# A change to a kernel

A Trainium2 kernel in Tile. Each change is traced through the code before it is run; then its result is given, and at the end why.

## The inputs

From the reference program:

~~~python
D_MODEL = 1024
BATCH = 1
SEQ = 512
DEPTH = 1
CHUNK = 64
Q_BLOCK = 128
TOKEN_BLOCK = 128
EPS = 1e-6
SB_HEADS = 8
SB_HEAD_DIM = 64
SB_WIDTH = SB_HEADS * SB_HEAD_DIM
MLA_HEADS = 8
MLA_NOPE_DIM = 64
MLA_ROPE_DIM = 32
MLA_QK_DIM = MLA_NOPE_DIM + MLA_ROPE_DIM
MLA_V_DIM = 64
MLA_Q_RANK = 384
MLA_KV_RANK = 256
MLA_WIDTH = MLA_HEADS * MLA_V_DIM
ROPE_THETA = 10000.0
MIX_WIDTH = SB_WIDTH + MLA_WIDTH
IN_SPLITS = (SB_WIDTH, 2 * SB_WIDTH, 3 * SB_WIDTH,
             3 * SB_WIDTH + MLA_Q_RANK,
             3 * SB_WIDTH + MLA_Q_RANK + MLA_KV_RANK)
IN_PROJ_WIDTH = 3 * SB_WIDTH + MLA_Q_RANK + MLA_KV_RANK + MLA_ROPE_DIM
PEER_HEADS = 8
PEER_N_KEYS = 128
PEER_N_EXPERTS = PEER_N_KEYS * PEER_N_KEYS
PEER_KEY_DIM = 256
PEER_HALF_DIM = PEER_KEY_DIM // 2
PEER_TOPK = 16
kernel_name = "hybrid_stickbreak_mla_peer_block"
_drawn_inputs = setup_inputs
def setup_inputs(seed: int = 0) -> dict:
    key = jax.random.key(seed)
    ks = jax.random.split(key, 20)
    f32 = jnp.float32
    def w(k_, shape, fan_in):
        return jax.random.normal(k_, shape, f32) * (fan_in ** -0.5)
    def gain(k_, shape):
        return 1.0 + 0.02 * jax.random.normal(k_, shape, f32)
    x = jax.random.normal(ks[0], (BATCH, SEQ, D_MODEL), f32)
    offset = jax.random.randint(ks[1], (BATCH, 1), 0, 1024, dtype=jnp.int32)
    positions = (offset + jnp.arange(SEQ, dtype=jnp.int32)[None, :]).astype(jnp.int32)
    return {
        "x": x,
        "positions": positions,
        "attn_norm": gain(ks[2], (DEPTH, D_MODEL)),
        "w_in": w(ks[3], (DEPTH, D_MODEL, IN_PROJ_WIDTH), D_MODEL),
        "cq_norm": gain(ks[4], (DEPTH, MLA_Q_RANK)),
        "w_uq": w(ks[5], (DEPTH, MLA_Q_RANK, MLA_HEADS * MLA_QK_DIM), MLA_Q_RANK),
        "ckv_norm": gain(ks[6], (DEPTH, MLA_KV_RANK)),
        "w_ukv": w(ks[7], (DEPTH, MLA_KV_RANK, MLA_HEADS * (MLA_NOPE_DIM + MLA_V_DIM)), MLA_KV_RANK),
        "q_norm": gain(ks[8], (DEPTH, MLA_QK_DIM)),
        "k_norm": gain(ks[9], (DEPTH, MLA_QK_DIM)),
        "sb_out_norm": gain(ks[10], (DEPTH, SB_WIDTH)),
        "mla_out_norm": gain(ks[11], (DEPTH, MLA_WIDTH)),
        "w_o": w(ks[12], (DEPTH, MIX_WIDTH, D_MODEL), MIX_WIDTH),
        "ffn_norm": gain(ks[13], (DEPTH, D_MODEL)),
        "peer_w_q": w(ks[14], (DEPTH, D_MODEL, PEER_HEADS * PEER_KEY_DIM), D_MODEL),
        "peer_sub_keys": w(ks[15], (DEPTH, 2, PEER_HEADS, PEER_N_KEYS, PEER_HALF_DIM), PEER_HALF_DIM),
        "peer_u": w(ks[16], (DEPTH, PEER_N_EXPERTS, D_MODEL), D_MODEL),
        "peer_v": w(ks[17], (DEPTH, PEER_N_EXPERTS, D_MODEL), D_MODEL),
    }
def setup_inputs(seed=0):
    import zlib
    import numpy as np
    out = dict(_drawn_inputs(seed))
    spreads = {}
    factors = {'attn_norm': 2.757,
     'cq_norm': 5.894,
     'ckv_norm': 3.828,
     'q_norm': 5.18,
     'k_norm': 5.21,
     'sb_out_norm': 5.402,
     'mla_out_norm': 5.436,
     'ffn_norm': 8.0,
     'peer_w_q': 5.32,
     'peer_sub_keys': 5.305,
     'peer_u': 5.844,
     'peer_v': 5.285}
    for name, (base, spread) in spreads.items():
        noise = np.random.default_rng([zlib.crc32(name.encode()), seed]).standard_normal(out[name].shape)
        drawn = base * np.exp(spread * noise) if base else spread * noise
        out[name] = __import__('jax').numpy.asarray(drawn.astype(out[name].dtype))
    for name, factor in factors.items():
        out[name] = (out[name] * factor).astype(out[name].dtype)
    return out
~~~

## The kernel

This version passes the check below. Parts that the changes do not touch are left out, as marked.

~~~python
import math
from contextlib import ExitStack
import numpy as np
import concourse.bacc as _bacc
import concourse.bass as bass
import concourse.tile as tile
from concourse import mybir
from concourse._compat import with_exitstack
from concourse.bass_utils import run_bass_kernel_spmd
F32 = mybir.dt.float32
F32R = mybir.dt.float32r
BF16 = mybir.dt.bfloat16
F16 = mybir.dt.float16
I32 = mybir.dt.int32
U32 = mybir.dt.uint32
AF = mybir.ActivationFunctionType
OP = mybir.AluOpType
AX = mybir.AxisListType
PS = bass.MemoryType.PSUM
P = 128
S = 512
D = 1024
KD = D // P
H = 8
NB = S // P
EPS = 1e-6
BIG = 1.0e30
NEG = -3.0e38
NKEY = 128
TOPK = 16
SLOTS = H * TOPK
TD = 384
GB = TD // P
GRP = 4
NG = NKEY // GRP
TB = 32
NTB = TD // TB
EQ = 8
LOC = {0: (0, 0), 1: (1, 0), 3: (1, 384), 2: (2, 0)}
BANKS = {"po": "o", "pl": "o", "pt": "t", "pm": "t", "y0": "x", "y1": "x", "y2": "x", "x0": "x", "x1": "x", "x2": "x"}
NBUF = {"o": 1, "t": 2, "x": 2}
CHUNKS = ((0, 512, (0,)), (1, 512, (1, 3)), (2, 256, (2,)))
LAG = 3
AHEAD = 100
GAHEAD = 300
MNB = 1
WB = 4
NW = 3
NR = 3
BEFORE = 76
STASH = 72
SCB = 4
EM0 = "ss0 lh0".split()
EM = "lm0 ss0 lh1 lo-1 sw0 lw0 so0".split()
ZB = 2
ORD0 = "x0 x1 x2 w1 x3 x4 x5 x6 x7 t".split()
ORD1 = "h0 wg0 l0 wg1 h1 wm0 l1 h2 wm1 l2 h3 l3 wh1 h4 wl1 l4 s0 h5 l5 s1 h6 l6 s2 h7 l7 s3 s4 s5 s6 s7".split()
WARM = 13
POOLQ = (1, 1)
POOLU = range(0, 32)
RATE = (0.5, 1.6, 1.05, 1.05, 0.5)
SEGS = ((0, 2, 16, 0), (2, 2, 8, 32), (4, 4, 4, 48), (8, 8, 2, 64))
NCAND = 80
GSCALE = 2.0 ** 15
QS = ((0, 5), (5, 8))
TWO_PI = 2.0 * math.pi
C1 = 6.28125
C2 = 0.0019350051879882812
C3 = TWO_PI - C1 - C2
MAGIC = 12582912.0
@with_exitstack
def hybrid_block(ctx: ExitStack, tc: tile.TileContext, A, out, out2, dbg=None, stop=None):
    nc = tc.nc
    dbg = dbg or {}
    def dump(name, ap):
        if name in dbg:
            nc.sync.dma_start(dbg[name], ap)
    def pool(stack, name, bufs=1, **kw):
        return stack.enter_context(tc.tile_pool(name=name, bufs=bufs, reuse_waits="tile", **kw))
    def copy_act(o, i, scale=1.0):
        return nc.scalar.activation(o, i, AF.Copy, scale=scale)
    keep = tc.keep_in_program_order
    def split(hi, lo, src, eng=None, fixed=False):
        a = copy_act(hi, src)
        if eng is nc.gpsimd:
            n = src.shape[-1] // 2
            for k in (slice(0, n), slice(n, 2 * n)):
                eng.tensor_sub(lo[:, k], src[:, k], hi[:, k].bitcast(F32))
            return
        b = nc.vector.tensor_sub(lo, src, hi.bitcast(F32))
        if fixed:
            keep(a)
            keep(b)
    def mm3(ps, wh, wl, xh, xl, start, stop):
        nc.tensor.matmul(ps, wh, xh, start=start, stop=False)
        nc.tensor.matmul(ps, wh, xl, start=False, stop=False)
        nc.tensor.matmul(ps, wl, xh, start=False, stop=stop)
    def wloader(ws, cap, nw=2, nr=3):
        def raw_load(src, n, name):
            raw = ws.tile([P, cap], F32, name=f"{name}_r", tag="wr", bufs=nr)[:, 0:n]
            nc.sync.dma_start(raw, src)
            return raw
        def wload(src, n, m, name, eng=None, fixed=False):
            with tc.high_priority(offset=AHEAD):
                return wload_(src, n, m, name, eng, fixed)
        def wload_(src, n, m, name, eng, fixed):
            return wsplit(raw_load(src, n * m, name), n, m, name, eng, fixed)
        def wparts(n, m, name):
            return [ws.tile([P, cap], F32R, name=f"{name}_{t}", tag=f"w{t}", bufs=nw)[:, 0:n * m] for t in "hl"]
        def wsplit(raw, n, m, name, eng=None, fixed=False):
            hi, lo = wparts(n, m, name)
            split(hi, lo, raw, eng, fixed)
            return wm3d((hi, lo), m)
        def wm3d(w, m):
            return [t.rearrange("p (n m) -> p n m", m=m) for t in w]
        return wload, raw_load, wparts, wm3d
    def ssum(acc, x, k):
        if k == 0:
            nc.gpsimd.tensor_copy(acc, x)
        else:
            nc.gpsimd.tensor_add(acc, acc, x)
    def rsqrt(pl, ps, n, tag, shape, into=None, fixed=False):
        v = pl.tile(shape, F32, name=f"rv_{tag}", tag=f"rv{shape[-1]}", bufs=1)
        nc.vector.tensor_scalar(v, ps, 1.0 / n, EPS, op0=OP.mult, op1=OP.add)
        r = (into or pl).tile(shape, F32, name=f"rr_{tag}", tag=f"rr_{tag}", bufs=1)
        a = nc.scalar.activation(r, v, AF.Ln)
        if fixed:
            keep(a)
        nc.scalar.activation(r, r, AF.Exp, scale=-0.5)
        nc.vector.scalar_tensor_tensor(v, v, -0.5, r, op0=OP.mult, op1=OP.mult)
        nc.vector.tensor_mul(v, v, r)
        nc.vector.scalar_tensor_tensor(r, v, 1.5, r, op0=OP.add, op1=OP.mult)
        return r
    cp = pool(ctx, "const")
    at = ctx.enter_context(ExitStack())
    ac = pool(at, "attc")
    def const(shape, dt, name, pl=ac):
        return pl.tile(shape, dt, name=name)
    gains = const([P, 31], F32, "gains", cp)
    g_attn, g_ffn = gains[:, 0:8], gains[:, 8:16]
    g_cq, g_ckv = gains[:, 16:19], gains[:, 19:21]
    g_sb, g_mla = gains[:, 21:25], gains[:, 25:29]
    g_q, g_k = gains[0:96, 29:30], gains[0:96, 30:31]
    ident = const([P, P], F32, "ident", cp)
    identb = const([P, P], BF16, "identb")
    ones = const([P, P], F32, "ones", cp)
    ntri = const([P, P], F32R, "ntri")
    causal = const([P, P], BF16, "causal")
    nones = const([P, P], F32R, "nones")
    nc.vector.memset(ones, 1.0)
    nc.gpsimd.affine_select(ident, ones, pattern=[[-1, P]], compare_op=OP.is_equal, fill=0.0,
                            base=0, channel_multiplier=1)
    def tables(tp, rows, posi):
        posf = tp.tile([P, NB], F32, name="posf")
        keep(nc.vector.tensor_copy(posf, posi))
        ang = tp.tile([P, NB, 16], F32, name="ang")
        rk = tp.tile([P, NB, 16], F32, name="rk")
        keep(nc.vector.tensor_mul(ang, posf[:, :, None].to_broadcast([P, NB, 16]),
                                  rows[:, None, 0:16].to_broadcast([P, NB, 16])))
        keep(nc.vector.tensor_scalar(rk, ang, 1.0 / TWO_PI, MAGIC, op0=OP.mult, op1=OP.add))
        keep(nc.vector.tensor_scalar(rk, rk, -MAGIC, None, op0=OP.add))
        for c in (C1, C2, C3):
            keep(nc.vector.scalar_tensor_tensor(ang, rk, -c, ang, op0=OP.mult, op1=OP.add))
        keep(nc.vector.tensor_scalar(ang, ang, math.pi, -math.pi, op0=OP.min, op1=OP.max))
        sin = tp.tile([P, NB, 16], F32, name="sin")
        cos = tp.tile([P, NB, 16], F32, name="cos")
        nsin = tp.tile([P, NB, 16], F32, name="nsin")
        hpi = tp.tile([P, 1], F32, name="hpi")
        nc.vector.memset(hpi, math.pi / 2)
        keep(nc.vector.scalar_tensor_tensor(cos, ang, -1.0, ang, op0=OP.mult, op1=OP.max))
        keep(nc.scalar.activation(sin, ang, AF.Sin))
        keep(nc.scalar.activation(cos, cos, AF.Sin, scale=-1.0, bias=hpi))
        def finish():
            keep(nc.scalar.preload_act_table_set("natural_log_exp_and_others"))
            products(tp, rows, sin, cos, nsin)
        return finish
    def products(tp, rows, sin, cos, nsin):
        nc.vector.tensor_scalar(nsin, sin, -1.0, None, op0=OP.mult)
        for tab, o in ((tabq, 16), (tabk, 48)):
            for half in range(2):
                hs = slice(16 * half, 16 * half + 16)
                g1 = rows[:, None, o + 16 * half:o + 16 * half + 16].to_broadcast([P, NB, 16])
                g2 = rows[:, None, o + 16 - 16 * half:o + 32 - 16 * half].to_broadcast([P, NB, 16])
                nc.vector.tensor_mul(tab[:, 0, :, hs], cos, g1)
                nc.vector.tensor_mul(tab[:, 1, :, hs], nsin if half == 0 else sin, g2)
        tri = tp.tile([P, P], F32, name="tri")
        nc.gpsimd.affine_select(tri, ones, pattern=[[-1, P]], compare_op=OP.is_ge, fill=0.0,
                                base=0, channel_multiplier=1)
        nc.vector.tensor_copy(identb, ident)
        nc.vector.tensor_scalar(ntri, tri, -1.0, None, op0=OP.mult)
        nc.vector.tensor_scalar(causal, tri, -BIG, None, op0=OP.mult)
        nc.vector.tensor_scalar(nones, ones, -1.0, None, op0=OP.mult)
    ap_ = pool(at, "stick")
    sbv = ap_.tile([P, NB, S], F32, name="sbv")
    sbq_h = ap_.tile([P, 4, S], F32R, name="sbq_h")
    sbq_l = ap_.tile([P, 4, S], F32R, name="sbq_l")
    sbk_h = ap_.tile([P, 4, S], F32R, name="sbk_h")
    sbk_l = ap_.tile([P, 4, S], F32R, name="sbk_l")
    def halves(h):
        par = h % 2
        return slice(64 * par, 64 * par + 64), slice(64 - 64 * par, 128 - 64 * par)
    la = at.enter_context(ExitStack())
    lp = pool(la, "latent")
    tabq = lp.tile([P, 2, NB, 32], F32, name="tabq")
    tabk = lp.tile([P, 2, NB, 32], F32, name="tabk")
    kp = lp.tile([P, NB, 32], F32, name="kp")
    kr = lp.tile([P, NB, 32], F32, name="kr")
    skp = lp.tile([P, NB], F32, name="skp")
# ... lines 209 to 211 left out
    with ExitStack() as pr:
        pp = pool(pr, "proj", side="right")
        ws = pool(pr, "wstream", side="right")
        wload, raw_load, wparts, wm3d = wloader(ws, KD * P)
        hh = pp.tile([P, KD, S], F32R, name="hh")
        hl = pp.tile([P, KD, S], F32R, name="hl")
        xs = [lp.tile([P, 4, S], F32, name=f"xs{j}", tag=f"xs{j}") for j in range(2)]
        xs = [xs[kk // 4][:, kk % 4] for kk in range(KD)]
        rows = pp.tile([P, 80], F32, name="rows")
        posi = pp.tile([P, NB], I32, name="posi")
        raws = {}
        with tc.high_priority(offset=5 * AHEAD):
            raws[0] = ws.tile([P, KD * P], F32, name="wm0_r", tag="wr", bufs=3)
            nc.scalar.dma_start(gains, A["gains"])
            for half in range(2):
                nc.scalar.dma_start(raws[0][:, 512 * half:512 * half + 512], A["wm"][0][:, 4 * half:4 * half + 4])
            for step in ORD0:
                if step == "t":
                    nc.sync.dma_start(posi, A["pos"])
                    nc.sync.dma_start(rows, A["rows"].to_broadcast([P, 80]))
                elif step[0] == "w":
                    raws[int(step[1])] = raw_load(A["wm"][int(step[1])], KD * P, f"wm{step[1]}")
                else:
                    nc.sync.dma_start(xs[int(step[1])], A["xT"][:, int(step[1])])
        psq = pz.tile([P, S], F32, name="psq", tag="z0")
        sqs = pp.tile([P, S], F32, name="sqs", tag="sqs", bufs=1)
        idle = pp.tile([P, S], BF16, name="idle")
        nc.gpsimd.memset(idle, 0.0)
        warm = pz.tile([P, S], F32, name="warm", tag="z2")
        for k in range(WARM):
            nc.tensor.matmul(warm, idle[:, 0:P], idle, start=True, stop=True)
        wm = {0: wparts(KD, P, "wm0")}
        for step in ORD1:
            what, k = step[:-1], int(step[-1])
            half = slice(512 * k, 512 * k + 512)
            if what == "h":
                keep(copy_act(hh[:, k], xs[k], scale=g_attn[:, k:k + 1]))
            elif what == "l":
                keep(nc.vector.scalar_tensor_tensor(hl[:, k], xs[k], g_attn[:, k:k + 1], hh[:, k].bitcast(F32),
                                                    op0=OP.mult, op1=OP.subtract))
            elif what == "wg":
                keep(copy_act(wm[0][0][:, half], raws[0][:, half]))
            elif what == "wm":
                keep(nc.vector.tensor_sub(wm[0][1][:, half], raws[0][:, half], wm[0][0][:, half].bitcast(F32)))
            elif what == "s":
                sq = pp.tile([P, S], F32, name="sq", tag="sq", bufs=2)
                keep(nc.scalar.activation(sq, xs[k], AF.Square))
                ssum(sqs, sq, k)
            elif what == "wh":
                wm[k] = wparts(KD, P, f"wm{k}")
                keep(copy_act(wm[k][0], raws[k]))
            else:
                keep(nc.vector.tensor_sub(wm[k][1], raws[k], wm[k][0].bitcast(F32)))
        wm = {k: wm3d(w, P) for k, w in wm.items()}
        def project(w, name):
            ps = pm.tile([P, S], F32, name=f"ps_{name}", tag="mm")
            for kk in range(KD):
                mm3(ps, w[0][:, kk], w[1][:, kk], hh[:, kk], hl[:, kk], kk == 0, kk == KD - 1)
            return ps
        def lowrank_raw(pss, name):
            n = len(pss)
            raw = pp.tile([P, n, S], F32, name=f"{name}_raw")
            sqs = pp.tile([P, S], F32, name=f"sqs{name}")
            for m in range(n):
                nc.vector.tensor_mul(raw[:, m], pss[m], rs)
                sq = pp.tile([P, S], F32, name="sq", tag="sq", bufs=2)
                nc.scalar.activation(sq, raw[:, m], AF.Square)
                ssum(sqs, sq, m)
            return raw, sqs
        def lowrank(raw, sqs, n, width, gain, name):
            pv = pz.tile([P, S], F32, name=f"{name}_v", tag="z2")
            nc.tensor.matmul(pv, ones, sqs, start=True, stop=True)
            r = rsqrt(pp, pv, width, name, [P, S])
            hi = lp.tile([P, n, S], F32R, name=f"{name}_h")
            lo = lp.tile([P, n, S], F32R, name=f"{name}_l")
            for m in range(n):
                nc.vector.scalar_tensor_tensor(raw[:, m], raw[:, m], gain[:, m:m + 1], r, op0=OP.mult, op1=OP.mult)
                split(hi[:, m], lo[:, m], raw[:, m])
            return hi, lo
        pss = [project(wm[m] if m in wm else wload(A["wm"][m], KD, P, f"wm{m}"), f"c{m}") for m in range(3)]
        tables(pp, rows, posi)()
        nc.tensor.matmul(psq, ones, sqs, start=True, stop=True)
        rs = rsqrt(pp, psq, D, "x", [P, S])
        cq = lowrank_raw(pss, "cq")
        pss = [project(wload(A["wm"][m], KD, P, f"wm{m}"), f"c{m}") for m in (3, 4)]
        ptr = pz.tile([P, S], F32, name="ptr", tag="z1")
        for b in range(NB):
            nc.tensor.transpose(ptr[:, b * P:(b + 1) * P], rs[:, b * P:(b + 1) * P], ident)
        rcol = pp.tile([P, NB], F32, name="rcol")
        nc.vector.tensor_copy(rcol, ptr[:, ::P])
        ckv = lowrank_raw(pss, "ckv")
        with ExitStack() as wv_:
            vp = pool(wv_, "wv", bufs=4)
            for j in range(2):
                js = slice(272 * j, 272 * j + 272)
                pv = [pm.tile([P, 272], F32, name=f"pv{b}{j}", tag="mm") for b in range(NB)]
                for kk in range(KD):
                    wvh = vp.tile([P, 272], F32R, name=f"wvh{j}{kk}", tag="wvh")
                    wvl = vp.tile([P, 272], F32R, name=f"wvl{j}{kk}", tag="wvl")
                    split(wvh, wvl, raw_load(A["wv"][:, kk, js], 272, f"wv{j}{kk}"))
                    st, sp = kk == 0, kk == KD - 1
                    if (j, kk) == (0, 1):
# ... lines 314 to 321 left out
                for b in range(NB):
                    if j == 0:
                        copy_act(sbv[:, b, 0:272], pv[b], scale=rcol[:, b:b + 1])
                    else:
                        copy_act(sbv[:, b, 272:512], pv[b][:, 0:240], scale=rcol[:, b:b + 1])
                        copy_act(kp[:, b], pv[b][:, 240:272], scale=rcol[:, b:b + 1])
        dump("sbv", sbv)
        w2 = la.enter_context(ExitStack())
        w2p = pool(w2, "w2")
        wqh = w2p.tile([P, 3, 768], F32R, name="wqh")
        wql = w2p.tile([P, 3, 768], F32R, name="wql")
        wkh = lp.tile([P, 2, 1024], F32R, name="wkh", tag="xs0")
        wkl = lp.tile([P, 2, 1024], F32R, name="wkl", tag="xs1")
        for m in range(8):
            ps = project(wload(A["wqk"][m], KD, P, f"wqk{m}"), f"qk{m}")
            t = pp.tile([P, S], F32, name="qkt", tag="qkt", bufs=2)
            if m % 2 == 0:
                nc.vector.scalar_tensor_tensor(t, ps, 0.125, rs, op0=OP.mult, op1=OP.mult)
                split(sbq_h[:, m // 2], sbq_l[:, m // 2], t)
            else:
                nc.vector.tensor_mul(t, ps, rs)
                split(sbk_h[:, m // 2], sbk_l[:, m // 2], t)
            if m < 3:
                split(wqh[:, m], wql[:, m], raw_load(A["wuq"][:, m], 768, f"wuq{m}"))
            elif m < 5:
                split(wkh[:, m - 3], wkl[:, m - 3], raw_load(A["wukv"][:, m - 3], 1024, f"wukv{m}"))
    om = ctx.enter_context(ExitStack())
    op_ = pool(om, "mixed", side="right")
    mixh = [op_.tile([P, 4, S], F32R, name=f"mixh{j}") for j in range(2)]
    mixl = [op_.tile([P, 4, S], F32R, name=f"mixl{j}") for j in range(2)]
    osq = [op_.tile([P, S], F32, name=f"osq{j}") for j in range(2)]
    rs_ = [None, None]
    wo, pairs = {}, {}
    def mixed(j, m, fixed=False):
        pt = pairs[j]
        hi, lo, gm = mixh[j][:, m], mixl[j][:, m], (g_sb, g_mla)[j][:, m:m + 1]
        a = copy_act(hi, pt, scale=gm)
        b = nc.vector.scalar_tensor_tensor(lo, pt, gm, hi.bitcast(F32), op0=OP.mult, op1=OP.subtract)
        if fixed:
            keep(a)
            keep(b)
    ml = at.enter_context(ExitStack())
    mp = pool(ml, "heads", side="right")
    qn = mp.tile([P, NB, H, 96], F32, name="qn")
    kn = mp.tile([P, NB, H, 96], F32, name="kn")
    vm = mp.tile([P, NB, H, 64], F32, name="vm")
    def rotate(pl, dst, src, tab, shape, nm, eng=nc.vector):
        u = pl.tile(shape, F32, name=f"ru{nm}", tag=f"ru{len(shape)}", bufs=2)
        w = pl.tile(shape, F32, name=f"rw{nm}", tag=f"rw{len(shape)}", bufs=2)
        half = shape[:-1] + [16]
        eng.tensor_mul(w[..., 0:16], src[..., 16:32], tab[1][..., 0:16].to_broadcast(half))
        eng.tensor_mul(w[..., 16:32], src[..., 0:16], tab[1][..., 16:32].to_broadcast(half))
        eng.tensor_mul(u, src, tab[0].to_broadcast(shape))
        eng.tensor_add(dst, u, w)
    def mmz(z, o, lhsT, rhs, start=False):
        nc.tensor.matmul(z[:, o:o + rhs.shape[-1]], lhsT, rhs, start=start, stop=False, skip_group_check=True)
    st_, stacks = {}, {}
    def stack_tiles(pl, k):
        t = [pl.tile([P, S], F32R, name=f"{nm}{k}") for nm in ("k2", "q2", "q0")]
        nc.gpsimd.memset(t[2][halves(k + 1)[0]].bitcast(F32), 0.0)
        return t
    def stack(h, t):
        own, other = halves(h)
        m = h // 2
        for k, rows, src in ((0, own, sbk_h), (0, other, sbk_l), (1, own, sbq_h), (1, other, sbq_h), (2, own, sbq_l)):
            nc.sync.dma_start(t[k][rows].bitcast(F32), src[own, m].bitcast(F32))
        stacks[h] = t
    def stick_scores(h, pl, tp):
        k2, q2, q0 = stacks.pop(h)
        z = [pz.tile([P, S], F32, name=f"z{h}{c}", tag=f"z{c}") for c in range(3)]
        sh, sl = {}, {}
        for c, cn, sbs in CHUNKS:
            for sb in sbs:
# ... lines 395 to 397 left out
                mmz(z[c], o, k2[:, ks], q0[:, t0:])
                mmz(z[c], o, identb, causal)
            w = tp.tile([P, S], F32, name=f"w{h}{c}", tag="w", bufs=WB if h else 1)[:, 0:cn]
            sh[c] = pl.tile([P, cn], F32R, name=f"sh{h}{c}", tag=f"sh{c}", bufs=1)
            sl[c] = pl.tile([P, cn], F32R, name=f"sl{h}{c}", tag=f"sl{c}", bufs=1)
# ... lines 403 to 405 left out
            nc.vector.scalar_tensor_tensor(w, z[c][:, 0:cn], 0.0, w, op0=OP.max, op1=OP.add)
            split(sh[c], sl[c], w)
        st_[h] = (z, sh, sl)
    early = pool(ml, "early", side="right")
    stk = [stack_tiles(early, 0)]
    stack(0, stk[0])
    with ExitStack() as pr:
        pp = pool(pr, "headt", side="right")
        sq = pp.tile([P, NB, 32], F32, name="sqp")
        nc.scalar.activation(sq, kp, AF.Square)
        nc.vector.reduce_sum(skp, sq, axis=AX.X)
        rotate(pp, kr, kp, (tabk[:, 0], tabk[:, 1]), [P, NB, 32], "k")
        for b in range(NB):
            if b == ZB and "ss0" in EM0:
                stick_scores(0, early, early)
            bs = slice(b * P, (b + 1) * P)
            pq = [pm.tile([P, 96 * (h1 - h0)], F32, name=f"pq{b}{h0}", tag="mm") for h0, h1 in QS]
            for m in range(3):
                for j, (h0, h1) in enumerate(QS):
                    js = slice(96 * h0, 96 * h1)
                    nc.tensor.matmul(pq[j], cq[0][:, m, bs], wqh[:, m, js], start=(m == 0), stop=False)
                    nc.tensor.matmul(pq[j], cq[1][:, m, bs], wqh[:, m, js], start=False, stop=False)
                    nc.tensor.matmul(pq[j], cq[0][:, m, bs], wql[:, m, js], start=False, stop=(m == 2))
            pk = [pm.tile([P, S], F32, name=f"pk{b}{j}", tag="mm") for j in range(2)]
# ... lines 430 to 435 left out
            sq = pp.tile([P, H, 96], F32, name="sqq", tag="sqq", bufs=2)
            for j, (h0, h1) in enumerate(QS):
                nc.scalar.activation(sq[:, h0:h1], pq[j].rearrange("p (h d) -> p h d", d=96), AF.Square)
            sk = pp.tile([P, H, 64], F32, name="sqk", tag="sqk", bufs=2)
            pkk = pk[0].rearrange("p (h d) -> p h d", d=64)
            nc.scalar.activation(sk, pkk, AF.Square)
            ss = pp.tile([P, 2 * H], F32, name="ss", tag="ss", bufs=2)
            nc.vector.reduce_sum(ss[:, 0:H], sq, axis=AX.X)
            nc.vector.reduce_sum(ss[:, H:], sk, axis=AX.X)
            nc.vector.tensor_scalar(ss[:, H:], ss[:, H:], skp[:, b:b + 1], None, op0=OP.add)
            r = rsqrt(pp, ss, 96, f"qk{b}", [P, 2 * H])
            last = b == NB - 1
            eng = nc.vector if last else nc.gpsimd
            for j, (h0, h1) in enumerate(QS):
                nc.vector.tensor_mul(qn[:, b, h0:h1], pq[j].rearrange("p (h d) -> p h d", d=96),
                                     r[:, h0:h1, None].to_broadcast([P, h1 - h0, 96]))
            rotate(pp, qn[:, b, :, 64:96], qn[:, b, :, 64:96], (tabq[:, 0, b, None], tabq[:, 1, b, None]),
                   [P, H, 32], f"q{b}", eng)
            nc.vector.tensor_mul(kn[:, b, :, 0:64], pkk, r[:, H:, None].to_broadcast([P, H, 64]))
            eng.tensor_mul(kn[:, b, :, 64:96], kr[:, b, None, :].to_broadcast([P, H, 32]),
                           r[:, H:, None].to_broadcast([P, H, 32]))
            copy_act(vm[:, b], pk[1].rearrange("p (h d) -> p h d", d=64))
    la.close()
    pj.close()
    with ExitStack() as aa:
        tp = pool(aa, "att_t", bufs=2)
        pa = pool(aa, "pa", bufs=1, space=PS)
        ax = pool(aa, "att_x")
        aug = ax.tile([104, S], F32, name="aug")
        augk = tp.tile([P, S], F32, name="augk", tag="w", bufs=WB)
        nc.sync.dma_start(aug[96:104], A["aug"][:, 0])
        nc.sync.dma_start(augk[96:104], A["aug"][:, 1])
        qa = [ax.tile([104, S], F32R, name=f"qa{k}") for k in range(2)]
        ka = [ax.tile([104, S], F32R, name=f"ka{k}") for k in range(2)]
        mxp = [ax.tile([P, 104], F32, name=f"mxp{k}") for k in range(2)]
        for k in range(2):
            nc.gpsimd.memset(mxp[k][:, 0:96], 0.0)
            nc.gpsimd.memset(mxp[k][:, 96:100], 1.0)
            nc.vector.tensor_copy(qa[k][96:104], aug[96:104])
            nc.vector.tensor_copy(ka[k][96:104], augk[96:104])
        stk.append(stack_tiles(ax, 1))
        stack(1, stk[1])
        def bank(nm, shape=None):
            tag = BANKS[nm[:2]]
            return pa.tile(shape or [P, S], F32, name=nm, tag=tag, bufs=NBUF[tag])
        def stick_weights(h):
            z, sh, sl = st_[h]
            a = {}
            for c, cn, sbs in CHUNKS:
                for part in (sh, sl):
                    mmz(z[c], 0, ntri, part[c])
                for sb in sbs:
                    for jb in range(sb + 1, NB):
                        cj, o = LOC[jb]
                        for part in (sh, sl):
                            mmz(z[c], LOC[sb][1] + (jb - sb) * P, nones, part[cj][:, o:o + (NB - jb) * P])
                a[c] = tp.tile([P, cn], F32, name=f"a{h}{c}", tag=f"a{c}")
                nc.scalar.activation(a[c], z[c][:, 0:cn], AF.Exp)
            st_[h] = a
        def stick_out(h):
            hs, a = slice(h * 64, (h + 1) * 64), st_.pop(h)
            own, other = halves(h)
            if h % 2 == 0:
                pl = op_ if h == H - 2 else tp
                pairs[0] = pl.tile([P, S], F32, name=f"pair0{h}", tag="pair0", bufs=1)
            o = pairs[0][own]
            po = bank(f"po{h}")
            for sb, rows in ((0, other), (1, own), (2, own), (3, other)):
                c, k = LOC[sb]
                nc.tensor.matmul(po[rows, sb * P:], sbv[:, sb, hs], a[c][:, k:k + (NB - sb) * P],
                                 start=(sb < 2), stop=(sb >= 2), skip_group_check=True)
            copy_act(o, po[other])
            nc.vector.tensor_add(o[:, P:], o[:, P:], po[own, P:])
            pair_done(0, h)
        def pair_done(j, h):
            if h % 2 == 0:
                return
            if h < H - 1:
                mixed(j, h // 2)
            if h == 1:
                nc.scalar.activation(osq[j], pairs[j], AF.Square)
            else:
                sq = tp.tile([P, S], F32, name=f"sq{j}{h}", tag=f"sq{j}", bufs=1)
                nc.scalar.activation(sq, pairs[j], AF.Square)
                nc.gpsimd.tensor_add(osq[j], osq[j], sq)
        lt = {}
        def latent_heads(h):
            parts = []
            for nm, src, g, hi in (("q", qn, g_q, qa[h % 2]), ("k", kn, g_k, ka[h % 2])):
                pt = bank(f"pt{nm}{h}")
                for b in range(NB):
                    nc.tensor.transpose(pt[0:96, b * P:(b + 1) * P], src[:, b, h, :], ident)
                lo = tp.tile([96, S], F32R, name=f"{nm}l{h}", tag=f"{nm}l")
                copy_act(hi[0:96], pt[0:96], scale=g)
                nc.vector.scalar_tensor_tensor(lo, pt[0:96], g, hi[0:96].bitcast(F32), op0=OP.mult, op1=OP.subtract)
                parts += [hi, lo]
            lt[h] = parts
        def latent_max(h):
# ... lines 534 to 543 left out
            pt = bank(f"pm{h}")
            nc.tensor.transpose(pt[0:104, 0:P], mx, ident)
            nc.vector.tensor_mul(qh[96:104].rearrange("r (c t) -> r c t", c=NB),
                                 aug[96:104].rearrange("r (c t) -> r c t", c=NB),
                                 pt[96:104, None, 0:P].to_broadcast([8, NB, P]))
        def latent_weights(h):
            qh, ql, kh, kl = lt[h]
            p = {}
            for c, cn, sbs in CHUNKS:
# ... lines 553 to 559 left out
                p[c] = tp.tile([P, cn], F32, name=f"p{h}{c}", tag=f"p{c}")
                nc.scalar.activation(p[c], x[:, 0:cn], AF.Exp, scale=96 ** -0.5)
            lt[h] = p
        def latent_out(h):
            p = lt.pop(h)
            own, other = halves(h)
            if h % 2 == 0:
                pl = op_ if h == H - 2 else tp
                pairs[1] = pl.tile([P, S], F32, name=f"pair1{h}", tag="pair1", bufs=1)
            po = bank(f"pl{h}")
            for sb in range(NB):
                c, k = LOC[sb]
                for rows, w in ((own, vm[:, sb, h]), (other, ones[:, 0:64])):
                    nc.tensor.matmul(po[rows, sb * P:], w, p[c][:, k:k + (NB - sb) * P],
                                     start=(sb == 0), stop=(sb == NB - 1), skip_group_check=True)
            if h % 2 == 0:
                pairs[2] = tp.tile([P, S], F32, name=f"r{h}", tag="r", bufs=1)
            copy_act(pairs[1][own], po[own])
            nc.vector.tensor_copy(pairs[2][own], po[other])
            if h % 2:
# ... lines 580 to 582 left out
        def scores_and_next(h):
            stick_scores(h, tp if h % 2 else early, tp)
            if h + 1 < H:
                stack(h + 1, stk[(h + 1) % 2])
        STEPS = {"lh": latent_heads, "lm": latent_max, "lw": latent_weights, "lo": latent_out,
                 "ss": scores_and_next, "sw": stick_weights, "so": stick_out}
        for step in EM0:
            if step != "ss0":
                STEPS[step[:2]](int(step[2:]))
        for h in range(H):
            for step in EM:
                k = h + int(step[2:])
                if 0 <= k < H and f"{step[:2]}{k}" not in EM0:
                    STEPS[step[:2]](k)
        latent_out(H - 1)
    at.close()
# ... lines 599 to 602 left out
    dp = ctx.enter_context(tc.tile_pool(name="scratch", bufs=1, space=bass.MemoryType.DRAM))
    gd = dp.tile([NG, P, NTB, GRP, TB], F32, name="gd")
    pd = dp.tile([NG, P, GRP, TD], F32, name="pd")
    rp = pool(ctx, "resid")
    x2 = rp.tile([P, KD, S], F32, name="x2")
    acc = rp.tile([P, D], F32, name="acc")
# ... lines 609 to 612 left out
    h2n = np_.tile([P, D], F32, name="h2n")
    pe_ = ctx.enter_context(ExitStack())
    hp = pool(pe_, "hid")
    h2h = hp.tile([P, KD, S], F32R, name="h2h")
    h2l = hp.tile([P, KD, S], F32R, name="h2l")
# ... lines 618 to 620 left out
    eh = ep.tile([P, KD, S], F32R, name="eh")
    el = ep.tile([P, KD, S], F32R, name="el")
    def scales():
        for j in range(2):
            ps = pm.tile([P, S], F32, name=f"ptr{j}", tag="sc")
            nc.tensor.matmul(ps, ones, osq[j], start=True, stop=True)
            rs_[j] = rsqrt(xp, ps, 512, f"mix{j}", [P, S], fixed=True)
    pv = pm.tile([P, S], F32, name="pv2", tag="sc")
    sqs = xp.tile([P, S], F32, name="sqs2", tag="sqs", bufs=1)
    pso = {}
    def project(dc, j):
        if j == 0:
            if dc not in wo:
                wo[dc] = wload(A["wo"][dc], KD, P, f"wo{dc}")
        ps = pso[dc, j] = pm.tile([P, S], F32, name=f"pso{dc}{j}", tag="mm", bufs=4)
        for kk in range(4):
            mm3(ps, wo[dc][0][:, 4 * j + kk], wo[dc][1][:, 4 * j + kk], mixh[j][:, kk], mixl[j][:, kk],
                kk == 0, kk == 3)
# ... lines 639 to 645 left out
    for dc in range(KD):
# ... lines 647 to 649 left out
        x = xp.tile([P, S], F32, name="xr", tag="xr", bufs=2)
        nc.sync.dma_start(x, A["xT"][:, dc])
        t = [xp.tile([P, S], F32, name=f"pn{j}", tag=f"pn{j}", bufs=2) for j in range(2)]
        nc.vector.tensor_mul(t[0], pso.pop((dc, 0)), rs_[0])
        nc.gpsimd.tensor_add(t[0], t[0], x)
        nc.vector.tensor_mul(t[1], pso.pop((dc, 1)), rs_[1])
        nc.vector.tensor_add(x2[:, dc], t[0], t[1])
        xg = xp.tile([P, S], F32, name="xg2", tag="xg", bufs=2)
        nc.vector.tensor_scalar(xg, x2[:, dc], g_ffn[:, dc:dc + 1], None, op0=OP.mult)
        split(eh[:, dc], el[:, dc], xg)
        sq = xp.tile([P, S], F32, name="sq2", tag="sq", bufs=2)
        nc.scalar.activation(sq, x2[:, dc], AF.Square)
        if dc < KD - 1:
            ssum(sqs, sq, dc)
    nc.tensor.matmul(pv, ones, sqs, start=True, stop=False)
    nc.tensor.matmul(pv, ones, sq, start=False, stop=True)
    r2 = rsqrt(xp, pv, D, "h2", [P, S], hp)
    def query(h, c, hi, lo):
        w = wload(A["wq"][2 * h + c], KD, P, f"wq{h}{c}", nc.gpsimd if POOLQ[c] and h else None)
        ps = pm.tile([P, S], F32, name=f"psx{h}{c}", tag="mm", bufs=4)
        for kk in range(KD):
            mm3(ps, w[0][:, kk], w[1][:, kk], hi[:, kk], lo[:, kk], kk == 0, kk == KD - 1)
        return ps
    early_q = [query(0, c, eh, el) for c in range(2)]
    for half in range(2):
        pt = [pm.tile([P, 4, P], F32, name=f"ptn{half}{j}", tag="g") for j in range(2)]
        for q in range(4):
            dc = 4 * half + q
            t = xp.tile([P, S], F32, name="h2r", tag="h2r", bufs=5)
            nc.vector.scalar_tensor_tensor(t, x2[:, dc], g_ffn[:, dc:dc + 1], r2, op0=OP.mult, op1=OP.mult)
            split(h2h[:, dc], h2l[:, dc], t)
            nc.tensor.transpose(pt[0][:, q], t[:, TD:], ident)
            nc.tensor.transpose(pt[1][:, q], x2[:, dc, TD:], ident)
        hs = slice(512 * half, 512 * half + 512)
        copy_act(h2n[:, hs], pt[0].rearrange("p a b -> p (a b)"))
        copy_act(acc[:, hs], pt[1].rearrange("p a b -> p (a b)"))
    dump("x2", x2)
    ee.close()
    mx_.close()
# ... lines 689 to 691 left out
    eidx = gp.tile([P, SLOTS], I32, name="eidx")
    coef = gp.tile([P, SLOTS], F32, name="coef")
    pre = gp.tile([P, SLOTS], F32, name="pre")
    gate = gp.tile([P, SLOTS], F32, name="gate")
    ready = [0]
    def gathers():
        rows = []
        def fetch(table, s, use):
            row = gp.tile([P, D], F32, name=f"row_{s}", tag="row", bufs=LAG + 2)
            tc.keep_in_program_order(nc.gpsimd.indirect_dma_start(
                out=row, out_offset=None, in_=table,
                in_offset=bass.IndirectOffsetOnAxis(ap=eidx[:, s:s + 1], axis=0)))
            rows.append((use, row, s))
        def use_u(row, s):
            tc.keep_in_program_order(nc.vector.tensor_tensor_reduce(row, row, h2n, 1.0, 0.0, OP.mult, OP.add,
                                                                    pre[:, s:s + 1]))
            if s % TOPK == TOPK - 1:
                hs = slice(s - TOPK + 1, s + 1)
                nc.scalar.activation(coef[:, hs], pre[:, hs], AF.Gelu)
                nc.vector.tensor_mul(coef[:, hs], coef[:, hs], gate[:, hs])
        def use_v(row, s):
            tc.keep_in_program_order(nc.vector.scalar_tensor_tensor(acc, row, coef[:, s:s + 1], acc,
                                                                    op0=OP.mult, op1=OP.add))
        for table, use in ((A["u"], use_u), (A["v"], use_v)):
            for s in range(SLOTS):
# ... lines 717 to 728 left out
    def gath(n, after=None):
        owed[0] += n
        if owed[0] < 1.0:
            return
        if after is not None:
            tok = gp.tile([1, 1], F32, name="tok", tag="tok", bufs=4)
            tc.keep_in_program_order(nc.gpsimd.tensor_copy(tok, after[0:1, 0:1].bitcast(F32)))
        while owed[0] >= 1.0:
            owed[0] -= 1.0
            if not next(gen, False):
                return
    kept = {}
    def keep_group(pl, g, **kw):
        t = pl.tile([P, GRP, TD], F32, name=f"kept{g}", **kw)
        kept.update({g * GRP + m: t[:, m] for m in range(GRP)})
# ... lines 744 to 749 left out
    ioti = sp_.tile([P, P], I32, name="ioti")
    nc.gpsimd.iota(ioti, pattern=[[1, P]], base=0, channel_multiplier=0)
    iota = sp_.tile([P, 64, 2], F16, name="iota")
    nc.vector.tensor_copy(iota, ioti.rearrange("p (a b) -> p a b", b=2))
    iom = sp_.tile([P, TOPK, TOPK], BF16, name="iom")
    nc.vector.tensor_copy(iom, ioti[:, 0:TOPK, None].to_broadcast([P, TOPK, TOPK]))
    bi = sp_.tile([P, NB, H, TOPK], F32, name="bi")
    bj = sp_.tile([P, NB, H, TOPK], F32, name="bj")
    bg = sp_.tile([P, NB, H, TOPK], F32, name="bg")
    def first(i):
        g, m = i // GRP, i % GRP
        w = wload(A["ut"][i], KD, P, f"u{i}", nc.gpsimd if i in POOLU else None)
        ps = pm.tile([P, TD], F32, name=f"psu{i}", tag="mm", bufs=4)
# ... lines 763 to 768 left out
        else:
            if m == 0:
                first.buf = pp_.tile([P, GRP, TD], F32, name=f"p{i}", tag="p", bufs=2)
# ... lines 772 to 779 left out
    def more(n, k=0):
        first.rate = k
        for _ in range(round(2 * n)):
            next(steps, None)
    def top16(v, ix, s, width, nm):
        s2 = sp_.tile([P, width], F32, name=f"s2{nm}", tag=f"s2{width}", bufs=2)
        nc.vector.max(v[:, 0:8], s)
        nc.vector.max_index(ix[:, 0:8], v[:, 0:8], s)
        nc.vector.match_replace(s2, v[:, 0:8], s, NEG)
        nc.vector.max(v[:, 8:16], s2)
        nc.vector.max_index(ix[:, 8:16], v[:, 8:16], s2)
    rt_ = sel_.enter_context(ExitStack())
    sp_ = pool(rt_, "route", side="right")
    def queries(h):
        skr = sp_.tile([P, 2 * P], F32, name=f"skr{h}", tag="skr", bufs=2)
        nc.sync.dma_start(skr, A["sk"][:, 2 * h:2 * h + 2, :])
        skh = sp_.tile([P, 2, P], F32R, name=f"skh{h}", tag="skh", bufs=2)
        skl = sp_.tile([P, 2, P], F32R, name=f"skl{h}", tag="skl", bufs=2)
        split(skh, skl, skr.rearrange("p (c n) -> p c n", c=2))
        both = []
        for c in range(2):
            if h:
                q = query(h, c, h2h, h2l)
            else:
                q = sp_.tile([P, S], F32, name=f"tq{c}", tag="tq", bufs=1)
                nc.vector.tensor_mul(q, early_q[c], r2)
            qh = sp_.tile([P, S], F32R, name=f"qh{h}{c}", tag="qh", bufs=2)
            ql = sp_.tile([P, S], F32R, name=f"ql{h}{c}", tag="ql", bufs=2)
# ... lines 808 to 810 left out
    def scores(h, parts):
        both = []
        for c, (qh, ql, kh, kl) in enumerate(parts):
            pc = pm.tile([P, NB, P], F32, name=f"pc{h}{c}", tag="sc")
# ... lines 815 to 819 left out
            sc = sp_.tile([P, NB, P], F32, name=f"sc{h}{c}", tag="sc", bufs=SCB)
# ... lines 821 to 824 left out
    for h in range(H):
# ... lines 826 to 830 left out
        tv = sp_.tile([P, 2, NB, TOPK], F32, name=f"tv{h}", tag="tv", bufs=2)
        ti = sp_.tile([P, 2, NB, TOPK], U32, name=f"ti{h}", tag="ti", bufs=2)
# ... lines 833 to 835 left out
        ca = sp_.tile([P, NB, NCAND], F32, name=f"ca{h}", tag="ca", bufs=2)
# ... lines 837 to 841 left out
        bv = sp_.tile([P, NB, TOPK], F32, name=f"bv{h}", tag="bv", bufs=2)
        bp = sp_.tile([P, NB, TOPK], I32, name=f"bp{h}", tag="bp", bufs=2)
        for b in range(NB):
            top16(bv[:, b], bp[:, b].bitcast(U32), ca[:, b], NCAND, f"{h}{b}")
        w_, u_, a_, t_ = [sp_.tile([P, NB, TOPK], I32, name=f"dec{k}{h}", tag=f"dec{k}", bufs=1) for k in range(4)]
# ... lines 847 to 853 left out
        ab = sp_.tile([P, 2, NB, TOPK], BF16, name=f"ab{h}", tag="ab", bufs=2)
        copy_act(ab[:, 0], a_)
        copy_act(ab[:, 1], t_)
        ti2 = sp_.tile([P, 2, NB * TOPK, 2], BF16, name=f"ti2{h}", tag="ti2", bufs=2)
        copy_act(ti2, ti.rearrange("p c t k -> p c (t k)")[:, :, :, None].to_broadcast([P, 2, NB * TOPK, 2]))
        for c, dst in ((0, bi), (1, bj)):
            full = [P, NB, TOPK, TOPK]
            eq = sp_.tile(full, BF16, name=f"eq{h}{c}", tag="eq", bufs=2)
# ... lines 862 to 866 left out
        d = sp_.tile([P, NB, TOPK], F32, name=f"d{h}", tag="dd", bufs=2)
        nc.vector.tensor_sub(d, bv, bv[:, :, 0:1].to_broadcast([P, NB, TOPK]))
        nc.scalar.activation(d, d, AF.Exp)
        sm = sp_.tile([P, NB], F32, name=f"sm{h}", tag="sm", bufs=2)
# ... lines 871 to 883 left out
    for b in range(GB):
        pt = pm.tile([P, 4, P], F32, name=f"pt{b}", tag="sc")
# ... lines 886 to 888 left out
        iT = sp_.tile(two, F16, name=f"iT{b}", tag="iT", bufs=2)
        jT = sp_.tile(two, F16, name=f"jT{b}", tag="jT", bufs=2)
        nc.vector.tensor_copy(iT, pt[:, 0, :, None].to_broadcast(two))
        nc.vector.tensor_copy(jT, pt[:, 1, :, None].to_broadcast(two))
        gT = [sp_.tile(two, F16, name=f"gT{b}{k}", tag=f"gT{k}", bufs=2) for k in range(2)]
        res = sp_.tile([P, P], F32, name=f"res{b}", tag="res", bufs=2)
# ... lines 895 to 897 left out
        for q in range(P // TB):
            gbuf = sp_.tile([P, NKEY, TB], F32, name=f"gbuf{b}{q}", tag="gbuf", bufs=2)
            for e in range(TB // EQ):
                t0 = q * TB + e * EQ
                full = [P, EQ, 64, 2]
                def per_token(a):
                    return a[:, t0:t0 + EQ, None, :].to_broadcast(full)
                def tokens(nm):
                    return sp_.tile(full, F16, name=f"{nm}{b}{t0}", tag=nm, bufs=2)
# ... lines 907 to 915 left out
                for t4 in range(EQ // 4):
                    pg = pm.tile([P, 4, P], F32, name=f"pg{b}{t0}{t4}", tag="g")
# ... lines 918 to 934 left out
    gr0 = kp_.tile([P, NTB, GRP, TB], F32, name="gr0")
# ... lines 936 to 946 left out
    pacc = [[pm.tile([P, S], F32, name=f"pacc{b}{j}") for j in range(2)] for b in range(GB)]
# ... lines 948 to 952 left out
    for n, i in enumerate(order):
        g, m = i // GRP, i % GRP
        if m == 0:
            if i < stash:
                pr = kp_.tile([P, GRP, TD], F32, name=f"pr{g}", **ring)
# ... lines 958 to 960 left out
            if n:
                gr = cp_.tile([P, NTB, GRP, TB], F32, name=f"gr{g}", tag="gr", bufs=3)
# ... lines 963 to 965 left out
        if n:
            cv = c.rearrange("p (b t) -> p b t", t=TB)
            keep(nc.vector.tensor_mul(cv, cv, gr[:, :, m]))
            ch = cp_.tile([P, TD], F32R, name=f"ch{i}", tag="ch", bufs=3)
            cl = cp_.tile([P, TD], F32R, name=f"cl{i}", tag="cl", bufs=3)
# ... lines 971 to 974 left out
        wh, wl = [t.rearrange("p n m -> p (n m)") for t in w]
# ... lines 976 to 985 left out
    for b in range(GB):
        for j in range(2):
            o = cp_.tile([P, S], F32, name=f"o{b}{j}", tag="gr", bufs=3)
            (copy_act if j else nc.vector.tensor_copy)(o, pacc[b][j])
            nc.sync.dma_start(out[b, :, S * j:S * j + S], o)
def lay(i):
    f = np.float32
    def c(a):
        return np.ascontiguousarray(a)
    def col(g):
        return g.reshape(-1, P).T
    def tiles(m):
        K, N = m.shape
        return c(m.reshape(K // P, P, N // P, P).transpose(2, 1, 0, 3))
    def kmajor(m):
        return c(m.reshape(-1, P, m.shape[1]).transpose(1, 0, 2))
    R = {}
    R["xT"] = c(i["x"][0].T.reshape(KD, P, S).transpose(1, 0, 2))
    R["pos"] = c(i["positions"].reshape(NB, P).T)
    half, own = (np.arange(S) % P < 64), np.arange(S) // P == np.arange(NB)[:, None]
# ... lines 1006 to 1020 left out
    R["wm"] = tiles(w[:, 1536:2176])
# ... lines 1022 to 1034 left out
def kernel(**inputs):
    arrays = lay({k: np.asarray(v) for k, v in inputs.items()})
    nc = _bacc.Bacc("TRN2", target_bir_lowering=False, num_devices=1)
    A = {n: nc.dram_tensor(n, a.shape, mybir.dt.from_np(a.dtype), kind="ExternalInput").ap() for n, a in arrays.items()}
    out = nc.dram_tensor("out_0_dram", (GB, P, D), F32, kind="ExternalOutput").ap()
    out2 = nc.dram_tensor("out_1_dram", (S - TD, D), F32, kind="ExternalOutput").ap()
# ... lines 1041 to 1048 left out
~~~

## The check

Each version is built for the chip and then run in the instruction-level simulator with its race detector on. The run must end, and the outputs must be finite and agree with the reference within bounds. A version can fail by a data race, a semaphore race, a deadlock, NaN or inf, wrong values, a read of memory that it has not written, or a refusal by the build. The simulator fills memory that was never written with NaN and refuses most reads of bytes that still belong to an earlier tile. Tile gives a tile its slot at its first write; tiles of one tag take their slots in the order in which the code first writes them, while other ready work may be reordered; a deadlock over slots is found when the kernel is built.

## Change 1, to the kernel above

~~~diff
--- before.py
+++ after.py
@@ -53,8 +53,8 @@
 EM0 = "ss0 lh0".split()
 EM = "lm0 ss0 lh1 lo-1 sw0 lw0 so0".split()
 ZB = 2
-ORD0 = "x0 x1 x2 w1 x3 x4 x5 x6 x7 t".split()
-ORD1 = "h0 wg0 l0 wg1 h1 wm0 l1 h2 wm1 l2 h3 l3 wh1 h4 wl1 l4 s0 h5 l5 s1 h6 l6 s2 h7 l7 s3 s4 s5 s6 s7".split()
+ORD0 = "x0 a b x1 x2 w1 x3 x4 x5 w2 x6 x7 t".split()
+ORD1 = "h0 wg0 l0 wg1 wm0 h1 wm1 l1 h2 l2 wh1 wl1 h3 l3 h4 l4 h5 l5 wh2 h6 l6 wl2 h7 l7 s0 s1 s2 s3 s4 s5 s6 s7".split()
 WARM = 13
 POOLQ = (1, 1)
 POOLU = range(0, 32)
@@ -150,6 +150,12 @@
     nc.vector.memset(ones, 1.0)
     nc.gpsimd.affine_select(ident, ones, pattern=[[-1, P]], compare_op=OP.is_equal, fill=0.0,
                             base=0, channel_multiplier=1)
+    tri = const([P, P], F32, "tri")
+    nc.gpsimd.affine_select(tri, ones, pattern=[[-1, P]], compare_op=OP.is_ge, fill=0.0, base=0, channel_multiplier=1)
+    keep(nc.vector.tensor_scalar(nones, ones, -1.0, None, op0=OP.mult))
+    keep(nc.vector.tensor_copy(identb, ident))
+    keep(nc.vector.tensor_scalar(ntri, tri, -1.0, None, op0=OP.mult))
+    keep(nc.vector.tensor_scalar(causal, tri, -BIG, None, op0=OP.mult))
     def tables(tp, rows, posi):
         posf = tp.tile([P, NB], F32, name="posf")
         keep(nc.vector.tensor_copy(posf, posi))
@@ -183,13 +189,6 @@
                 g2 = rows[:, None, o + 16 - 16 * half:o + 32 - 16 * half].to_broadcast([P, NB, 16])
                 nc.vector.tensor_mul(tab[:, 0, :, hs], cos, g1)
                 nc.vector.tensor_mul(tab[:, 1, :, hs], nsin if half == 0 else sin, g2)
-        tri = tp.tile([P, P], F32, name="tri")
-        nc.gpsimd.affine_select(tri, ones, pattern=[[-1, P]], compare_op=OP.is_ge, fill=0.0,
-                                base=0, channel_multiplier=1)
-        nc.vector.tensor_copy(identb, ident)
-        nc.vector.tensor_scalar(ntri, tri, -1.0, None, op0=OP.mult)
-        nc.vector.tensor_scalar(causal, tri, -BIG, None, op0=OP.mult)
-        nc.vector.tensor_scalar(nones, ones, -1.0, None, op0=OP.mult)
     ap_ = pool(at, "stick")
     sbv = ap_.tile([P, NB, S], F32, name="sbv")
     sbq_h = ap_.tile([P, 4, S], F32R, name="sbq_h")
@@ -223,12 +222,14 @@
         with tc.high_priority(offset=5 * AHEAD):
             raws[0] = ws.tile([P, KD * P], F32, name="wm0_r", tag="wr", bufs=3)
             nc.scalar.dma_start(gains, A["gains"])
-            for half in range(2):
-                nc.scalar.dma_start(raws[0][:, 512 * half:512 * half + 512], A["wm"][0][:, 4 * half:4 * half + 4])
+            keep(copy_act(pp.tile([P, 1], F32, name="tab"), ones[:, 0:1]))
             for step in ORD0:
                 if step == "t":
                     nc.sync.dma_start(posi, A["pos"])
                     nc.sync.dma_start(rows, A["rows"].to_broadcast([P, 80]))
+                elif step in "ab":
+                    half = "ab".index(step)
+                    nc.sync.dma_start(raws[0][:, 512 * half:512 * half + 512], A["wm"][0][:, 4 * half:4 * half + 4])
                 elif step[0] == "w":
                     raws[int(step[1])] = raw_load(A["wm"][int(step[1])], KD * P, f"wm{step[1]}")
                 else:
~~~

### Trace

**Step 1. The hunks.**
- Hunk 1: `ORD0` gains `a`, `b` and `w2`. `ORD1` gains `wh2` and `wl2`, interleaves differently, and puts `s0`..`s7` last. This touches tags `wr` (bufs=3), `wh`, `wl` (`nw`) and `sq`.
- Hunk 2: `tri` moves to pool `ac`. The writes of `nones`, `identb`, `ntri` and `causal` move to the top, wrapped in `keep`.
- Hunk 3: the same five instructions leave `products`.
- Hunk 4: the two half loads of `raws[0]` move from the ScalarE queue to the sync queue. A new `[P, 1]` tile `tab` is written by a kept `copy_act` from `ones[:, 0:1]`.

**Step 2. Parsing of the new steps.** Does `elif step in "ab"` catch other steps? It is a substring test: `"a"` and `"b"` match, while `"x1"` and `"w2"` do not, and `"t"` is taken earlier. `a` gives half 0, columns 0:512 from `A["wm"][0][:, 0:4]`. `b` gives half 1, columns 512:1024 from `[:, 4:8]`. Both halves are written, fp32 to fp32 with no cast. In `ORD1`, `wh2` splits into `what="wh"`, `k=2`, and `wl2` falls into the `else`. All of `h0..h7`, `l0..l7` and `s0..s7` appear, each `l` after its `h`. `wg0` precedes `wm0` and `wg1` precedes `wm1`. `raws[2]` is set by `w2` before `wh2` reads it. The parsing is sound.

**Step 3. The moved constants.** `nc.vector.memset(ones, 1.0)` is written before `tri`, `nones` and `tab` read it. `ident` is written before `identb` copies it, and `tri` before `ntri` and `causal`. The four kept VectorE instructions depend only on the memset and the two `affine_select` calls, none of which needs a later instruction. Their readers (`mmz` in `stick_scores` and `stick_weights`) come much later. In `products` the removed block carried only waits on `ones`, `ident` and `tri`, and these move with the instructions. `tri` costs 512 bytes per partition in `ac` until `at.close()`, and `tab` one padded slot. The SBUF total cannot be formed, since some pools are left out.

**Step 4. The new ScalarE instruction.** `copy_act(tab, ones[:, 0:1])` is an fp32 SBUF-to-SBUF Copy, which is legal for the engine. Before it stands the `gains` DMA issue, and after it the kept `h0`. It waits only for the memset of `ones`, and nothing reads `tab`. No cycle starts here.

**Step 5. Tag `wr`, 3 slots.** The first writes in code order are `wm0_r` (at `a`), `wm1_r` (at `w1`) and `wm2_r` (at `w2`). Three tiles fit three slots, so no load in `ORD0` waits for a release. The fourth, `wm3_r`, waits for the last reader of an earlier raw tile, for example `wm1` on `raws[0]`, which is reached early.

**Step 6. Tags `wh` and `wl`.** The call is `wloader(ws, KD * P)` against `def wloader(ws, cap, nw=2, nr=3)`, so `wparts` allocates with `bufs=nw`, which is 2. The module constant `NW = 3` disagrees with this count. The printed call passes no `nw`, so `NW` does not reach this pool and 2 stands. First writes on tag `wh`:
- `wm0_h` at `wg0`: slot 1 of 2.
- `wm1_h` at `wh1`: slot 2 of 2.
- `wm2_h` at `wh2`: no free slot until `wm0_h` or `wm1_h` is released.

Tag `wl` runs the same way: `wm0_l` at `wm0`, `wm1_l` at `wl1`, and `wm2_l` at `wl2` needs a release.

**Step 7. What releases `wm0_h`?** Its readers are the matmuls of `project(wm[0], "c0")`:
`mm3(ps, w[0][:, kk], w[1][:, kk], hh[:, kk], hl[:, kk], kk == 0, kk == KD - 1)`.
- `kk=0` reads `wm0_h[:, 0]`, `hh[:, 0]`, `hl[:, 0]`, all written early.
- `kk=5` needs `h5` and `l5`, which stand before `wh2`.
- `kk=6` reads `wm0_h[:, 6]` with `hh[:, 6]`, written by `h6`.
- `kk=7` reads `wm0_h[:, 7]` with `hh[:, 7]` and `hl[:, 7]`, written by `h7` and `l7`.

The tile is released only after `kk=7`. `wm1_h` is read by `project(wm[1], "c1")` with the same `hh[:, 6]` and `hh[:, 7]`, so neither slot frees before `h7` has run.

**Step 8. Can `h6` and `h7` pass `wh2`?** Tile may reorder other ready work, so plain code order would not bind them. Both lines, however, are wrapped in `keep`, which is `tc.keep_in_program_order`:
`keep(copy_act(hh[:, k], xs[k], scale=g_attn[:, k:k + 1]))` and `keep(copy_act(wm[k][0], raws[k]))`.
Both are ScalarE activations, and `ORD1` reads `h5 l5 wh2 h6 l6 wl2 h7 l7`. The kept ScalarE order is therefore `h5, wh2, h6, h7`. So once `wh2` is kept ahead of `h6`, `h6` cannot be ordered before it. The chain is: `wh2` needs a `wh` slot, the slot needs matmul `kk=6` of `c0`, that matmul needs `h6`, and `h6` stands behind `wh2`. The cycle is closed.

**Step 9. The same test on VectorE.** The kept order is `l6, wl2, l7`. `wl2` writes `wm2_l` and needs a `wl` slot. `wm0_l` is last read by `nc.tensor.matmul(ps, wl, xh, ...)` at `kk=7`, and that matmul follows `matmul(ps, wh, xl, ...)` in the same accumulation, which reads `hl[:, 7]` from `l7`. `l7` is kept behind `wl2`, giving a second cycle of the same form.

**Step 10. Why the old order had no cycle.** There `ORD1` split only `wm0` and `wm1`, two tiles on two slots. `wm2` came from `wload(A["wm"][m], ...)` with `fixed=False`, issued after every `h` and `l` step, so its wait for a slot blocked nothing that `c0` needed.

**Step 11. Remaining places.** Tag `sq` has bufs=2. `s2` waits for `ssum` on GpSimd to read the tile of `s0`, and `ssum` depends only on that tile and on `sqs`. `s0` still initialises `sqs` through `k == 0`, ahead of `s1..s7`. `psq` reads `sqs` after `s7`. The `xs` tiles stay alive until `s3` (`xs0`) and `s7` (`xs1`), and `wkh`/`wkl` on tags `xs0`/`xs1` are written far later. `wm = {k: wm3d(w, P) ...}` covers keys 0, 1, 2, so `m in wm` holds for all three projections. The PSUM pools `pm` and `pz` are defined in left-out lines, and the change does not alter their use.

**Step 12. Weighing.** One fault is found: the third tile on the two-slot tags `wh` and `wl` is written by a kept instruction that stands before `h6`, `h7` and `l7`, which the release of both slots depends on. It holds on every schedule that honours `keep`, and a deadlock over slots is found when the kernel is built. A lack of SBUF space from the longer-lived `tri` is only possible and the growth is small. The forecast is a deadlock, reported at the build.

Verdict before the run: it deadlocks (chance of passing: 6 in 100).

### Result

The version deadlocked.

~~~text
DeadlockException: Deadlock detected!
Tile wm2_h_170 (needed by I-172, InstActivation from kernel.py::81) is waiting for a slot of tag 'wh' of pool 'wstream' (bufs=2); all of that tag's slots are held by wm0_h_148, wm1_h_160.
Tile wv00_r_417 (needed by I-418, InstDMACopy from kernel.py::101) is waiting for a slot of tag 'wr' of pool 'wstream' (bufs=3); all of that tag's slots are held by wm2_r_124, wm3_r_329, wm4_r_360.
If the tiles on a line above must be live at the same time, raise bufs= for their tag or give some of them another tag.
  line 1042, in kernel: with tile.TileContext(nc) as tc:
~~~

## Trying a fix

Steps 6 to 9 found this fault. The message's `wm2_h_170` is the tile of `wh2`, and `wm0_h_148` and `wm1_h_160` hold both slots of tag `wh`. Its second line is a result: `wm2_r_124` keeps a `wr` slot from `wv00_r_417` because its split never runs. Both kept splits must stand behind every `h` and `l` step.

~~~diff
--- before.py
+++ after.py
@@ -55,5 +55,5 @@
 ZB = 2
 ORD0 = "x0 a b x1 x2 w1 x3 x4 x5 w2 x6 x7 t".split()
-ORD1 = "h0 wg0 l0 wg1 wm0 h1 wm1 l1 h2 l2 wh1 wl1 h3 l3 h4 l4 h5 l5 wh2 h6 l6 wl2 h7 l7 s0 s1 s2 s3 s4 s5 s6 s7".split()
+ORD1 = "h0 wg0 l0 wg1 wm0 h1 wm1 l1 h2 l2 wh1 wl1 h3 l3 h4 l4 h5 l5 h6 l6 h7 l7 s0 s1 s2 s3 s4 s5 s6 s7 wh2 wl2".split()
 WARM = 13
 POOLQ = (1, 1)
~~~

All matmuls of `c0` now need only steps ahead of `wh2` and `wl2`, so `wm0_h` and `wm0_l` are released and the kept splits run. That frees `wm2_r` for the later raw loads. The squares wait only for `ssum` on GpSimd. No tile or buffer is added, so SBUF use is unchanged. The early load of `wm2_r` and the moved constants stay. The remaining risk is a fault in those parts that the failed build hid, which seems small. Chance of passing: 90 in 100.

The patched version passed the check.

The pass confirms that the kept order made the cycle; the patched version was not run on a chip. The patch cures the fault and gives up the third split's place among the `h` and `l` steps; standing behind `s0` to `s7` as well is not needed. "Both kept splits must stand behind" is too strong: a third slot on both tags would break the cycle too. "The squares wait only for `ssum`" is false: they also read `xs[k]`.

## Why change 1 failed

A kept instruction that first writes a tile must not wait for a slot whose release needs an instruction that `keep` holds behind it on its own engine. The rule comes from the code, `bufs=nw` and `keep`, and the build's message bears it out. Before the change, `wm2` came from `wload` with `fixed=False`, after all of `ORD1`.

On a chip. The build stops while the instructions are being ordered, so no program exists and nothing reaches a chip.

The trace in hindsight. Step 8 decided it, on the two slots counted in step 6 and the last readers found in step 7. Step 7 names only the matmuls as readers of `wm0_h`; the kept subtractions `wm0` and `wm1` read it too, but they stand ahead of `wh2` and do not change the result. The message's `bufs=2` settles that `NW = 3` does not reach tag `wh` of `wstream`. Step 5 stopped at the fourth `wr` tile and did not follow the later blockage at `wv00_r_417`. The `wl` cycle of step 9 is not named in the message, and no version with only that cycle was run; the patched version lacks it. The SBUF doubt of steps 3 and 12, which rested on left-out pools, is settled for the patched version, which also holds `tri` and `tab` and builds.

To carry over. When a change adds or moves a `keep`-ordered first write of a tile on a tag whose `bufs` slots are already held, find the last readers of the holders and check that those of at least one holder need, directly or through other instructions, no instruction that `keep` holds behind that write on the same engine. Take the slot count from the actual call and its defaults.
